# A change to a kernel

A Trainium2 kernel in raw Bass. Each change is traced through the code before it is run; then its result is given, and at the end why.

## The inputs

From the reference program:

~~~python
D_MODEL = 1024
BATCH = 1
SEQ = 256
DEPTH = 2
GRID_W = 64
NA_HEADS = 8
NA_HEAD_DIM = 64
NA_WIDTH = NA_HEADS * NA_HEAD_DIM
NA_KH_MAX = 8
NA_KW = 16
FN_GROUPS = 8
FN_GROUP_DIM = 64
FN_WIDTH = FN_GROUPS * FN_GROUP_DIM
LRU_BLOCKS = 8
LRU_BLOCK_DIM = 64
LRU_WIDTH = LRU_BLOCKS * LRU_BLOCK_DIM
LRU_C = 8.0
CONV_W = 4
CONV_PAD_LEFT = 2
N_BRANCH = 3
BRANCH_WIDTH = 512
SPLITS = [NA_WIDTH, 2 * NA_WIDTH, 3 * NA_WIDTH, 3 * NA_WIDTH + FN_WIDTH,
          3 * NA_WIDTH + FN_WIDTH + LRU_WIDTH, 3 * NA_WIDTH + FN_WIDTH + 2 * LRU_WIDTH]
IN_COLS = 3 * NA_WIDTH + FN_WIDTH + 2 * LRU_WIDTH + N_BRANCH * D_MODEL
D_FF = 3 * D_MODEL
N_EXPERTS = 8
TOP_K = 2
D_FF_EXPERT = D_FF // TOP_K
N_DENSE = (DEPTH + 1) // 2
N_MOE = DEPTH // 2
RMS_EPS = 1e-6
kernel_name = 'hybrid_na_fnet_rglru_moe_encoder'
_drawn_inputs = setup_inputs
def setup_inputs(seed: int = 0) -> dict:
    key = jax.random.key(seed)
    ks = jax.random.split(key, 24)
    f32 = jnp.float32
    def nrm(kk, shape, scale):
        return jax.random.normal(kk, shape, f32) * scale
    a_c = jax.random.uniform(ks[11], (DEPTH, 2, LRU_WIDTH), f32, 0.9, 0.999)
    a_base = a_c ** (1.0 / LRU_C)
    lru_lambda = jnp.log(a_base) - jnp.log1p(-a_base)
    return {
        'x': nrm(ks[0], (BATCH, SEQ, D_MODEL), 1.0),
        'norm_mix_g': 1.0 + nrm(ks[1], (DEPTH, D_MODEL), 0.02),
        'w_in': nrm(ks[2], (DEPTH, D_MODEL, IN_COLS), D_MODEL ** -0.5),
        'b_in': nrm(ks[3], (DEPTH, IN_COLS), 0.02),
        'na_rpb': nrm(ks[4], (DEPTH, NA_HEADS, 2 * NA_KH_MAX - 1, 2 * NA_KW - 1), 0.02),
        'conv_w': nrm(ks[5], (DEPTH, CONV_W, LRU_WIDTH), CONV_W ** -0.5),
        'conv_b': nrm(ks[6], (DEPTH, LRU_WIDTH), 0.02),
        'lru_wa': nrm(ks[7], (DEPTH, 2, LRU_BLOCKS, LRU_BLOCK_DIM, LRU_BLOCK_DIM), LRU_BLOCK_DIM ** -0.5),
        'lru_ba': nrm(ks[8], (DEPTH, 2, LRU_WIDTH), 0.02),
        'lru_wx': nrm(ks[9], (DEPTH, 2, LRU_BLOCKS, LRU_BLOCK_DIM, LRU_BLOCK_DIM), LRU_BLOCK_DIM ** -0.5),
        'lru_bx': nrm(ks[10], (DEPTH, 2, LRU_WIDTH), 0.02),
        'lru_lambda': lru_lambda,
        'w_branch': nrm(ks[12], (DEPTH, N_BRANCH, BRANCH_WIDTH, D_MODEL), BRANCH_WIDTH ** -0.5),
        'w_out': nrm(ks[13], (DEPTH, D_MODEL, D_MODEL), D_MODEL ** -0.5),
        'norm_ffn_g': 1.0 + nrm(ks[14], (DEPTH, D_MODEL), 0.02),
        'ffn_w_gu': nrm(ks[15], (N_DENSE, D_MODEL, 2 * D_FF), D_MODEL ** -0.5),
        'ffn_w_down': nrm(ks[16], (N_DENSE, D_FF, D_MODEL), D_FF ** -0.5),
        'router_w': nrm(ks[17], (N_MOE, D_MODEL, N_EXPERTS), D_MODEL ** -0.5),
        'moe_w_gu': nrm(ks[18], (N_MOE, N_EXPERTS, D_MODEL, 2 * D_FF_EXPERT), D_MODEL ** -0.5),
        'moe_w_down': nrm(ks[19], (N_MOE, N_EXPERTS, D_FF_EXPERT, D_MODEL), D_FF_EXPERT ** -0.5),
        'final_g': 1.0 + nrm(ks[20], (D_MODEL,), 0.02),
    }
def setup_inputs(seed=0):
    import zlib
    import numpy as np
    out = dict(_drawn_inputs(seed))
    spreads = {}
    factors = {'na_rpb': 14.599, 'lru_ba': 26.001, 'lru_bx': 7.631, 'final_g': 8.692}
    for name, (base, spread) in spreads.items():
        noise = np.random.default_rng([zlib.crc32(name.encode()), seed]).standard_normal(out[name].shape)
        drawn = base * np.exp(spread * noise) if base else spread * noise
        out[name] = __import__('jax').numpy.asarray(drawn.astype(out[name].dtype))
    for name, factor in factors.items():
        out[name] = (out[name] * factor).astype(out[name].dtype)
    return out
~~~

## The kernel

This version passes the check below. Parts that the changes do not touch are left out, as marked.

~~~python
import math
from contextlib import ExitStack
import numpy as np
import concourse.bass as bass
from concourse import mybir
F32 = mybir.dt.float32
F32R = mybir.dt.float32r
U32 = mybir.dt.uint32
I32 = mybir.dt.int32
ALU = mybir.AluOpType
ACT = mybir.ActivationFunctionType
AX_X = mybir.AxisListType.X
GELU_C = math.sqrt(2 / math.pi)
P = 128
SEQ, D = 256, 1024
TT = SEQ // P
KC = D // P
GRID_W = 64
# ... lines 19 to 21 left out
BR = 512
BC = BR // P
IN_COLS = 3 * BR + BR + 2 * BR + 3 * D
D_FF = 3 * D
E, FE = 8, D_FF // 2
SCALE = HD ** -0.5
EPS = 1e-6
NEG = -1e30
BT_SLOTS = ROWS + 2
# ... lines 31 to 37 left out
UF, UX, Q, K, V, UG = 3, 4, 0, 1, 2, 5
GROUPS = [UF, UX, Q, K, V, UG] + list(range(6, 12))
GATE0 = 6
U_IN = 4 * len(GROUPS)
BRANCHES = [(dg, k) for dg in range(2) for k in (1, 2, 0)]
# ... lines 43 to 48 left out
U_EX = 12 * FE_STEPS
BASE_MIX = [0, U_MIX + U_FF]
BASE_FF = U_MIX
BASE_MOE = 2 * U_MIX + U_FF
# ... lines 53 to 59 left out
def constants():
# ... lines 61 to 70 left out
    col = i % GRID_W
# ... lines 72 to 78 left out
        at = C_DFT + t * SEQ
# ... lines 80 to 85 left out
def build(nc, x, norm_mix_g, w_in, b_in, rpb, conv_w, conv_b, lru_wa, lru_ba, lru_wx, lru_bx,
          lru_lambda, w_branch, w_out, norm_ffn_g, ffn_w_gu, ffn_w_down, router_w, moe_w_gu,
          moe_w_down, final_g, consts, out):
    with ExitStack() as ctx:
        def sb(name, shape, dt=F32):
            return ctx.enter_context(nc.sbuf_tensor(name, shape, dt))
        def sem(name):
            return ctx.enter_context(nc.semaphore(name))
        raw = sb("raw", [P, RAW, UNIT])
        w_hi = sb("w_hi", [P, RH, UNIT], F32R)
        w_lo = sb("w_lo", [P, RH, UNIT], F32R)
        h = sb("h", [P, TT, D])
        xh = sb("xh", [P, KC, SEQ], F32R)
        xl = sb("xl", [P, KC, SEQ], F32R)
        yh = sb("yh", [P, 3 * BC, SEQ], F32R)
# ... lines 101 to 106 stand in the diff
        xrow = gflat[:, 2 * D:3 * D]
        xt_full = gflat[:, 4 * D:6 * D]
        xt_3d = xt_full.rearrange("p (c s) -> p c s", c=KC)
        silu_t = gflat[:, 3 * D:4 * D]
        weighted = gflat[:, 5 * D:5 * D + P]
        prod_t = gflat[:, 4 * D:5 * D]
        W = BC * SEQ
        N_BIAS, N_UX = HEADS * BT_SLOTS * GRID_W, BC * (SEQ + 4)
# ... lines 115 to 117 left out
        q_t, k_t, conv_t = (a.rearrange("p (c s) -> p c s", c=BC) for a in (q_t, k_t, conv_t))
# ... lines 119 to 121 left out
        row = sb("row", [P, D])
# ... lines 123 to 125 left out
        col = sb("col", [P, 192])
        col2 = sb("col2", [P, 120])
# ... lines 128 to 139 left out
        hn_rows = nc.dram_tensor("hn_rows", (SEQ, D), F32, kind="Internal").ap()
        eps_t = sb("eps_t", [P, 1])
        g_rows = p_t[0:KC, 0, 0, 0:P]
        g_col = col[:, 184:184 + KC]
        ps = ctx.enter_context(nc.psum_tensor("ps", [P, 8, 512], F32))
        ux_in = ux_t[:, :, 2:2 + SEQ]
        cflat = conv_t[:, :, :].rearrange("p c s -> p (c s)")
        ident = cst[:, C_ID:C_ID + P]
        tri = cst[:, C_TRI:C_TRI + P]
        ones = cst[:, C_ONE:C_ONE + P]
        NB = IN_COLS // P
        O_CW = 2 * NB
        O_CB = O_CW + 2 * 4 * BC
        O_BA = O_CB + 2 * BC
# ... lines 154 to 160 stand in the diff
        smax, nmax, rsum, rrec = (small[:, 184 + 4 * i:188 + 4 * i].rearrange("p (b h) -> p b h", b=2) for i in range(4))
        logit = small[:, 16:32].rearrange("p (t e) -> p t e", t=TT)
        top8 = small[:, 32:48].rearrange("p (t e) -> p t e", t=TT)
        oh1 = small[:, 48:64].rearrange("p (t e) -> p t e", t=TT)
        oh2 = small[:, 64:80].rearrange("p (t e) -> p t e", t=TT)
# ... lines 166 to 172 left out
        ss_half, rms_bias = col[:, 184:186], col[:, 186:188]
# ... lines 174 to 178 left out
        yhf = yh[:, :, :].rearrange("p c s -> p (c s)")
        ylf = yl[:, :, :].rearrange("p c s -> p (c s)")
        xhf = xh[:, :, :].rearrange("p c s -> p (c s)")
        xlf = xl[:, :, :].rearrange("p c s -> p (c s)")
        raw_full = [sem(f"raw_full{i}") for i in range(RAW)]
        mix_full = [sem(f"mix_full{i}") for i in range(RAW_MOE - RAW)]
        hi_done, lo_done, unit_used = sem("hi_done"), sem("lo_done"), sem("unit_used")
        g_in, g_turned, g_ok0 = sem("g_in"), sem("g_turned"), sem("g_ok0")
        first_h, first_l = sem("first_h"), sem("first_l")
        ident_in, const_in, vec_in, rw_in = sem("ident_in"), sem("const_in"), sem("vec_in"), sem("rw_in")
        x_in = [sem(f"x_in{t}") for t in range(TT)]
        bias_in = [sem(f"bias_in{hp}") for hp in range(HEADS // 2)]
        wlru_in, row_in = sem("wlru_in"), sem("row_in")
        vec_t, col_ok, lam_act, col2_ok, zeroed = sem("vec_t"), sem("col_ok"), sem("lam_act"), sem("col2_ok"), sem("zeroed")
        eps_ok, bias_ok = sem("eps_ok"), sem("bias_ok")
        h_ready, squares, rms_ok, normed = sem("h_ready"), sem("squares"), sem("rms_ok"), sem("normed")
        xt_ps, xh_ok, xl_ok, acc_first = sem("xt_ps"), sem("xh_ok"), sem("xl_ok"), sem("acc_first")
        evac_a, evac_d = sem("evac_a"), sem("evac_d")
        f1_ps, ut_a, ut_d, f2_ps, yb_full, yb_h, yb_l = sem("f1_ps"), sem("ut_a"), sem("ut_d"), sem("f2_ps"), sem("yb_full"), sem("yb_h"), sem("yb_l")
        conv_ok, lru_ps, lru_tanh, lru_dec, mult_in, mult_ok, scanned = (
            sem("conv_ok"), sem("lru_ps"), sem("lru_tanh"), sem("lru_dec"), sem("mult_in"), sem("mult_ok"), sem("scanned"))
# ... lines 200 to 206 stand in the diff
            sem("xt_a"), sem("xt_d"), sem("lg_ps"), sem("g_first"), sem("lg_d"), sem("w2_ok"), sem("mask_ok"), sem("comb_ok"), sem("pos_ps"),
            sem("cnt_ps"), sem("cnt_ok"))
        gw_ok = sem("gw_ok")
        rows_out, token_ok, row_ps, row_ok, xr_in = sem("rows_out"), sem("token_ok"), sem("row_ps"), sem("row_ok"), sem("xr_in")
        g_ok, gth_ps, xgh_ok, xgl_ok, gt_ps, gt_ok, slot_zero, ysh_ok, ysl_ok, sc_ps, sc_add = (
            sem("g_ok"), sem("gth_ps"), sem("xgh_ok"), sem("xgl_ok"), sem("gt_ps"), sem("gt_ok"), sem("slot_zero"),
            sem("ysh_ok"), sem("ysl_ok"), sem("sc_ps"), sem("sc_add"))
        half_down, half_sq, half_ok = sem("half_down"), sem("half_sq"), sem("half_ok")
        out_ok, stored = sem("out_ok"), sem("stored")
# ... lines 216 to 221 stand in the diff
            return l * sum(which) + sum(which[:n + 1])
        def ff_count(p, e, s):
            return 2 * FF_STEPS + E * FE_STEPS * p + FE_STEPS * e + s + 1
        def at_count(p, s):
            return E * FE_STEPS * p + s + 1
# ... lines 227 to 260 left out
        def _(sp):
            def load(base, k, src, i=0, per=0):
# ... lines 263 to 265 left out
                if u >= ring:
                    sp.wait_ge(lo_done, i * per + (u - ring + 1))
# ... lines 268 to 286 left out
            def load_vectors():
                sp.dma_start(rows_in[0:2 * NB, 0, :], b_in.rearrange("l (j p) -> (l j) p", p=P)).then_inc(vec_in, 16)
# ... lines 289 to 336 left out
            def experts(p):
                base = BASE_MOE + p * E * U_EX
# ... lines 339 to 369 left out
        def _(pool):
            def load_row(src, offset, read=None, count=0):
                if read is not None:
                    pool.wait_ge(read, count)
                pool.dma_start(row[:, :], bass.AP(src.tensor, offset, [[0, P], [1, D]])).then_inc(row_in, 16)
            def mask_tables(l, hp):
# ... lines 376 to 378 left out
                m = cst[:, C_MASK:C_MASK + GRID_W].unsqueeze(1).to_broadcast([P, n, GRID_W])
                pool.tensor_tensor(bias_t[:, n * hp:n * hp + n, :], bias_t[:, n * hp:n * hp + n, :], m,
                                   ALU.add).then_inc(bias_ok, 1)
            def mixer(l):
# ... lines 383 to 389 stand in the diff
            mixer(1)
            load_row(final_g, 0, normed, 2 * TT * 4)
            for t in range(TT):
                pool.wait_ge(normed, 2 * (TT * 3 + t + 1))
# ... lines 394 to 400 left out
        def _(act):
# ... lines 402 to 406 left out
            def hi(base, k, i=0, per=0):
# ... lines 408 to 410 left out
                act.wait_ge(arrived, 16 * (per // ring) * i + count)
                if u >= RH:
                    act.wait_ge(unit_used, i * per + last_reader(u))
                act.activation(halves(u)[0], src, ACT.Copy).then_inc(hi_done, 1)
# ... lines 415 to 419 left out
            def last_norm(t):
# ... lines 421 to 426 left out
                act.activation(rms[:, t:t + 1], ss[:, t:t + 1], ACT.Sqrt, scale=1.0 / D,
                               bias=rms_bias[:, t:t + 1]).then_inc(rms_ok, 1)
            def norm(n, t):
# ... lines 430 to 435 left out
                act.activation(rms[:, t:t + 1], ss[:, t:t + 1], ACT.Sqrt, scale=1.0 / D,
                               bias=eps_t[:, 0:1]).then_inc(rms_ok, 1)
# ... lines 438 to 440 left out
            def first_hi(t, pairs):
                act.wait_ge(g_ok0, 1)
                for r in pairs:
                    act.wait_ge(xt_ps, 2 * t + r // 2 + 1)
                    for c in (2 * r, 2 * r + 1):
                        ins = act.activation(xh[:, c, P * t:P * t + P], first_turned(t, c), ACT.Copy,
                                             scale=g_col[:, c:c + 1])
                    ins.then_inc(first_h, 1)
            def norm_hi(n, t, b):
                act.wait_ge(xt_ps, 4 * n + 2 * t + b + 1)
                act.activation(xh[:, 4 * b:4 * b + 4, P * t:P * t + P],
                               ps[:, 4 + 2 * t + b, :].rearrange("p (c s) -> p c s", c=4), ACT.Copy).then_inc(xh_ok, 1)
            def enter(n, B):
# ... lines 454 to 457 left out
                hi(B, 2)
                norm_hi(n, 0, 0)
                hi(B, 3)
                norm_hi(n, 0, 1)
# ... lines 462 to 467 stand in the diff
                    first_loads()
                    norm_table(0)
                    norm(0, 0)
                    hi(B, 0)
# ... lines 472 to 481 left out
                for k in range(U_MIX):
                    if l == 0 and k == 4:
                        act.wait_ge(col_ok, 1)
                        link(act.activation(lam_w[:, 0, :], col[:, O_LAM:O_LAM + 16], ACT.Abs))
                        act.activation(lam_w[:, 1, :], lam_w[:, 0, :], ACT.Exp, scale=-1.0).then_inc(lam_act, 1)
# ... lines 487 to 490 left out
                    if k <= U_IN and k % 4 == 0 and n >= 0 and ACT_EVACS[n]:
                        g = GROUPS[n]
                        act.wait_ge(unit_used, group_end(l, n))
                        b0 = 2 * (n % 2)
                        bc = l * NB + 4 * g
                        if g == Q:
                            for m in range(2):
                                i = act.activation(q_t[:, m, :], ps[:, b0, SEQ * m:SEQ * m + SEQ], ACT.Identity,
                                                   scale=SCALE, bias=col2[:, O_BQ + 4 * l + m:O_BQ + 4 * l + m + 1])
                        elif g in (K, UX, UG):
                            for m in range(2):
                                dst = {K: k_t[:, m, :], UX: ux_t[:, m, 2:2 + SEQ],
                                       UG: ug_t[:, SEQ * m:SEQ * m + SEQ]}[g]
# ... lines 504 to 515 stand in the diff
                            i = act.activation(lru[:, 0, SEQ * m:SEQ * m + SEQ], ps[:, 4 + m, 0:SEQ], ACT.Copy)
                        i.then_inc(ut_a, 1)
                    if k == AT_F2 + 1:
                        act.wait_ge(yb_full, l + 1)
                        act.activation(yhf[:, D:2 * D], lru[:, 2, :], ACT.Copy).then_inc(yb_h, 1)
                    for d, at in ((0, AT_LF), (1, AT_LB)):
                        if k == at or k == at + 1:
# ... lines 523 to 526 left out
                            for m in range(BC):
                                o = (O_HBA, O_HBX)[g] + (2 * l + d) * BC + m
# ... lines 529 to 532 left out
                        if k == at + 2:
                            act.wait_ge(lru_tanh, 2 * (2 * l + d) + 1)
                            dst = uf_t[:, :] if d else lru[:, 2, :]
                            for m in range(BC):
                                o = (2 * l + d) * BC + m
                                i = act.activation(dst[:, SEQ * m:SEQ * m + SEQ], lru[:, 0, SEQ * m:SEQ * m + SEQ],
                                                   ACT.Tanh, scale=col2[:, O_SP + o:O_SP + o + 1],
                                                   bias=col2[:, O_SP + o:O_SP + o + 1])
                            i.then_inc(lru_dec, 1)
                        if k == at + 4:
                            act.wait_ge(lru_dec, 2 * (2 * l + d) + 1)
                            for m in range(BC):
                                o = (2 * l + d) * BC + m
                                i = act.activation(lru[:, 0, SEQ * m:SEQ * m + SEQ], lru[:, 0, SEQ * m:SEQ * m + SEQ],
                                                   ACT.Exp, scale=col2[:, O_NSP + o:O_NSP + o + 1],
                                                   bias=col2[:, O_NSP + o:O_NSP + o + 1])
# ... lines 549 to 553 left out
                    if k == AT_GELU + 2:
                        act.wait_ge(gelu_in, l + 1)
                        act.activation(lru[:, 0, :], lru[:, 0, :], ACT.Tanh, scale=GELU_C).then_inc(gelu_t, 1)
                    if k == AT_GELU + 5:
                        act.wait_ge(yc_ok, l + 1)
                        act.activation(yhf[:, 2 * D:3 * D], lru[:, 1, :], ACT.Copy, scale=0.5).then_inc(yc_h, 1)
                    j = (k - AT_ATT) // 2 if (k - AT_ATT) % 2 == 0 else -1
                    if 2 <= j < NA + 2:
# ... lines 562 to 564 left out
                        act.activation(pt_t[:, :, :].rearrange("p h s -> p (h s)"), ps[:, 7, :],
                                       ACT.Copy).then_inc(pt_ok, 1)
                    if 0 <= j < NA:
                        act.wait_ge(s_max, NA * l + j + 1)
                        for hh in range(2):
                            ins = act.activation(p_t[:, j % 2, hh, :], p_t[:, j % 2, hh, :], ACT.Exp,
                                                 bias=nmax[:, j % 2, hh:hh + 1], accum_out=rsum[:, j % 2, hh:hh + 1])
                        ins.then_inc(p_exp, 1)
                    if j >= 4 and j % 2 == 0 and j - 3 < NA:
                        hp = (j - 3) // 2
# ... lines 575 to 585 stand in the diff
            def step_hi(n, dst, i=0, per=0):
                for b in range(2):
                    act.wait_ge(prod_ok, 2 * i * per + (2 * n - 1 + b))
                    act.activation(dst[:, 512 * b:512 * b + 512], prod_t[:, 512 * b:512 * b + 512],
                                   ACT.Copy).then_inc(ah_ok, 1)
            def turned_hi():
                for t in range(TT):
                    act.wait_ge(ft_ps, t + 1)
                    act.activation(yh[:, 0:4, P * t:P * t + P], ps[:, 4 + t, :].rearrange("p (c s) -> p c s", c=4),
                                   ACT.Copy).then_inc(ah_ok, 1)
# ... lines 596 to 625 left out
            def experts(p):
# ... lines 627 to 631 left out
                def weighted_g(e):
                    act.wait_ge(g_ok, e + ((E + 1) * p + 1))
                    act.activation(gc_t[:, :, :], g_t[:, ::2, :].bitcast(F32), ACT.Copy)
                    for t in range(TT):
                        ins = act.activation(gw_t[:, t, :], g_t[:, 2 * t, :].bitcast(F32), ACT.Copy,
                                             scale=comb[:, t, bass.ds(e, 1)])
                    ins.then_inc(gw_ok, 1)
                def gather_hi(n, e):
                    for b in range(2):
                        act.wait_ge(gth_ps, e * 2 + (2 * n + b + 1))
                        act.activation(xg_h[:, 512 * b:512 * b + 512], ps[:, 6 + b, :], ACT.Copy).then_inc(xgh_ok, 1)
                def rows_hi(n, e):
                    last = n % (E + 1) == 0
                    if not last:
                        act.wait_ge(unit_used, e * U_EX + B)
                    for b in range(2):
# ... lines 648 to 651 left out
                        ins = act.activation(ys_h[:, 512 * b:512 * b + 512], ps[:, 4 + b, :], ACT.Copy,
                                             scale=slot_w)
                        ins.then_inc(ysh_ok, 1)
                def product_hi(e, s):
                    act.wait_ge(at_ps, e * FE_STEPS + at_count(p, s))
                    o = 2048 + 512 * (s % 2)
                    act.activation(yhf[:, o:o + 512], ps[:, 2 * (s % 2), :], ACT.Copy).then_inc(ah_ok, 1)
                if p == 0:
                    norm_table(3)
                    for t in range(TT):
# ... lines 662 to 665 left out
                        act.activation(xt_3d[:, 0:4, P * t:P * t + P], ps[:, 4 + 2 * t, :].rearrange("p (c s) -> p c s", c=4),
                                       ACT.Copy).then_inc(xt_a, 1)
# ... lines 668 to 684 left out
                def turn(e, last):
                    rows_hi((E + 1) * p + 1, e)
                    for k in range(AHEAD_MOE, U_EX + AHEAD_MOE):
# ... lines 688 to 697 left out
                        if k == 16 + AHEAD_MOE:
                            act.wait_ge(gt_ps, e + (E * p + 1))
                            act.activation(gt_t[:, :], ps[:, 6, 0:P], ACT.Copy).then_inc(gt_ok, 1)
                            act.activation(weighted, ps[:, 6, P:2 * P], ACT.Copy, accum_out=slot_w).then_inc(gt_ok, 1)
# ... lines 702 to 734 left out
        def _(dve):
# ... lines 736 to 741 left out
            def lo(base, k, i=0, per=0):
                u = base + k
                dve.wait_ge(hi_done, i * per + (u + 1))
                w_h, w_l = halves(u)
                dve.tensor_tensor(w_l, place(u)[0], w_h.bitcast(F32), ALU.subtract).then_inc(lo_done, 1)
            def norm(n, t):
# ... lines 748 to 754 stand in the diff
                        dve.tensor_scalar(hn[:, t, q], h[:, t, q], rinv[:, t:t + 1], None, ALU.mult).then_inc(normed, 1)
                        continue
                    dve.scalar_tensor_tensor(out=hn[:, t, q], in0=h[:, t, q], scalar=rinv[:, t:t + 1],
                                             in1=row[:, q], op0=ALU.mult, op1=ALU.mult).then_inc(out_ok if n == 4 else normed, 1)
            def first_columns():
                dve.wait_ge(g_turned, 1)
                dve.tensor_copy(g_col, ps[:, 3, 0:KC]).then_inc(g_ok0, 1)
                dve.wait_ge(g_ok0, 1)
            def first_lo(t, pairs):
                for r in pairs:
                    dve.wait_ge(first_h, 4 * t + r + 1)
                    for c in (2 * r, 2 * r + 1):
                        at = (slice(None), c, slice(P * t, P * t + P))
# ... lines 768 to 770 left out
            def norm_lo(n, t, b):
                dve.wait_ge(xh_ok, 4 * (n - 1) + 2 * t + b + 1)
                at = (slice(None), slice(4 * b, 4 * b + 4), slice(P * t, P * t + P))
                dve.tensor_tensor(xl[at], ps[:, 4 + 2 * t + b, :].rearrange("p (c s) -> p c s", c=4),
                                  xh[at].bitcast(F32), ALU.subtract).then_inc(xl_ok, 1)
# ... lines 776 to 797 left out
            def set_up_columns():
                dve.wait_ge(const_in, 16)
                dve.wait_ge(vec_t, 1)
                dve.tensor_copy(col[:, 0:2 * NB], ps[:, 4, 0:2 * NB])
                link(dve.tensor_copy(col[:, 2 * NB:N_COL], ps[:, 5, 0:N_COL - 2 * NB]))
                dve.tensor_scalar(col2[:, O_HBA:O_HBA + 32], col[:, O_BA:O_BA + 32], 0.5, None, ALU.mult)
# ... lines 804 to 811 stand in the diff
                link(dve.tensor_scalar(lam_w[:, 2, :], lam_w[:, 1, :], 2.0, None, ALU.add))
                link(dve.reciprocal(lam_w[:, 2, :], lam_w[:, 2, :]))
                link(dve.tensor_tensor(lam_w[:, 2, :], lam_w[:, 2, :], lam_w[:, 1, :], ALU.mult))
                link(dve.tensor_tensor(lam_w[:, 3, :], lam_w[:, 2, :], lam_w[:, 2, :], ALU.mult))
                link(dve.tensor_scalar(lam_w[:, 4, :], lam_w[:, 3, :], 1.0 / 19, None, ALU.mult))
                for odd in range(17, 1, -2):
                    link(dve.scalar_tensor_tensor(out=lam_w[:, 4, :], in0=lam_w[:, 4, :], scalar=1.0 / odd,
                                                  in1=lam_w[:, 3, :], op0=ALU.add, op1=ALU.mult))
                link(dve.scalar_tensor_tensor(out=lam_w[:, 4, :], in0=lam_w[:, 4, :], scalar=1.0, in1=lam_w[:, 2, :],
                                              op0=ALU.add, op1=ALU.mult))
                link(dve.scalar_tensor_tensor(out=lam_w[:, 4, :], in0=lam_w[:, 4, :], scalar=2.0, in1=lam_w[:, 5, :],
                                              op0=ALU.mult, op1=ALU.add))
                dve.tensor_scalar(col2[:, O_SP:O_SP + 16], lam_w[:, 4, :], 4.0, None, ALU.mult)
                dve.tensor_scalar(col2[:, O_NSP:O_NSP + 16], lam_w[:, 4, :], -4.0, None, ALU.mult).then_inc(col2_ok, 1)
            def mixer(l):
# ... lines 827 to 841 left out
                for k in range(U_MIX):
# ... lines 843 to 846 left out
                    n = k // 4 - 1
                    if k <= U_IN and k % 4 == 0 and n >= 0 and DVE_EVACS[n]:
                        g = GROUPS[n]
                        dve.wait_ge(unit_used, group_end(l, n))
# ... lines 851 to 857 stand in the diff
                                i = dve.tensor_tensor(dst, ps[:, b0 + t, :], row[:, off:off + BR], ALU.add)
                            i.then_inc(evac_d, 1)
                        else:
                            for m in range(2, 4):
                                src = ps[:, b0 + 1, SEQ * (m - 2):SEQ * (m - 2) + SEQ]
                                if g == Q:
                                    i = dve.tensor_scalar(q_t[:, m, :], src, col[:, bc + m:bc + m + 1], SCALE,
                                                          ALU.add, ALU.mult)
# ... lines 866 to 871 left out
                            i.then_inc(evac_d, 1)
                    if AT_CONV <= k < AT_CONV + 4:
                        tap = k - AT_CONV
                        if tap == 0:
                            dve.wait_ge(evac_a, evacs(ACT_EVACS, l, 1))
                            dve.wait_ge(evac_d, evacs(DVE_EVACS, l, 1))
# ... lines 878 to 897 left out
                    if k == AT_F2:
# ... lines 899 to 910 left out
                        dve.tensor_tensor(half[:, :, 1:P], half[:, :, 1:P], sines[:, :, 1:P],
                                          ALU.add).then_inc(yb_full, 1)
# ... lines 913 to 917 left out
                    if 0 <= j < NA:
# ... lines 919 to 924 left out
                        bias = bias_t[:, 2 * hp * BT_SLOTS:2 * (hp + 1) * BT_SLOTS, :]\
# ... lines 926 to 944 left out
                    for d, at in ((0, AT_LF), (1, AT_LB)):
                        t_buf = uf_t[:, :] if d else lru[:, 2, :]
                        if k == at + 5:
# ... lines 948 to 951 left out
                            dve.scalar_tensor_tensor(out=t_3d, in0=ux_in, scalar=1.0, in1=t_3d,
                                                     op0=ALU.add, op1=ALU.mult).then_inc(mult_in, 1)
# ... lines 954 to 957 left out
                        if k == at + 7:
                            first = SEQ - 1 if d else 0
# ... lines 960 to 965 left out
                        if k == at + 8:
                            if d:
                                dve.tensor_tensor_scan(t_buf[:, ::-1], lru[:, 0, ::-1], lru[:, 1, ::-1], 0.0,
                                                       ALU.mult, ALU.add).then_inc(scanned, 1)
                            else:
                                dve.tensor_tensor_scan(t_buf, lru[:, 0, :], lru[:, 1, :], 0.0,
                                                       ALU.mult, ALU.add).then_inc(scanned, 1)
                    if k == AT_GELU + 0:
                        dve.wait_ge(scanned, 2 * l + 2)
                        dve.wait_ge(evac_a, evacs(ACT_EVACS, l, 5))
                        dve.wait_ge(evac_d, evacs(DVE_EVACS, l, 5))
# ... lines 977 to 984 left out
                    if k == AT_GELU + 4:
                        dve.wait_ge(gelu_t, l + 1)
                        dve.scalar_tensor_tensor(out=lru[:, 1, :], in0=lru[:, 0, :], scalar=1.0, in1=lru[:, 2, :],
                                                 op0=ALU.add, op1=ALU.mult).then_inc(yc_ok, 1)
                    if k == AT_GELU + 7:
                        dve.wait_ge(yc_h, l + 1)
                        dve.scalar_tensor_tensor(out=ylf[:, 2 * D:3 * D], in0=lru[:, 1, :], scalar=0.5,
                                                 in1=yhf[:, 2 * D:3 * D].bitcast(F32), op0=ALU.mult,
                                                 op1=ALU.subtract).then_inc(yc_l, 1)
                    nb = (k - U_IN) // 2 - 1
                    if U_IN < k <= U_IN + U_BR and (k - U_IN) % 2 == 0:
                        dg, br = BRANCHES[nb]
# ... lines 997 to 1026 stand in the diff
            def product(n, b_u, u_end, i=0, per=0, units=0):
                dve.wait_ge(unit_used, i * units + u_end)
                if n > 1:
                    dve.wait_ge(al_ok, 2 * i * per + 2 * (n - 1))
                for b in range(2):
                    dve.wait_ge(silu_ok, 2 * i * per + (2 * n - 1 + b))
                    dve.tensor_tensor(prod_t[:, 512 * b:512 * b + 512], ps[:, b_u + b, :],
                                      silu_t[:, 512 * b:512 * b + 512], ALU.mult).then_inc(prod_ok, 1)
            def step_lo(n, i=0, per=0, at=0):
                for b in range(2):
                    dst = slice(at + 512 * b, at + 512 * b + 512)
                    dve.wait_ge(ah_ok, 2 * i * per + (2 * n - 1 + b))
                    dve.tensor_tensor(ylf[:, dst], prod_t[:, 512 * b:512 * b + 512], yhf[:, dst].bitcast(F32),
# ... lines 1040 to 1076 left out
            def experts(p):
# ... lines 1078 to 1105 left out
                def scatter_add(n, e, qs=range(4)):
                    for q in qs:
                        half, t = q // 2, q % 2
                        dve.wait_ge(sc_ps, e * 4 + (4 * (n - 1) + q + 1))
                        dve.tensor_tensor(h[:, t, 512 * half:512 * half + 512], ps[:, (6, 7, 4, 5)[q], :],
                                          h[:, t, 512 * half:512 * half + 512], ALU.add).then_inc(sc_add, 1)
# ... lines 1112 to 1176 left out
                dve.tensor_scalar(rms_bias, ss_half, 1.0 / D, EPS, ALU.mult, ALU.add).then_inc(half_ok, 1)
# ... lines 1178 to 1183 left out
            def top_two(t):
# ... lines 1185 to 1191 left out
                dve.scalar_tensor_tensor(out=mask[:, t, 0:E], in0=number, scalar=idxf[:, t, 0:1], in1=oh2[:, t, :],
                                         op0=ALU.is_equal, op1=ALU.add).then_inc(mask_ok, 1)
# ... lines 1194 to 1225 left out
        def _(pe):
            mm = pe.matmul
            def mm3(dst, ah, al, bh, bl, first, last):
                mm(dst, ah, bh, start=first, stop=False, skip_group_check=True)
                mm(dst, ah, bl, start=False, stop=False, skip_group_check=True)
                return mm(dst, al, bh, start=False, stop=last, skip_group_check=True)
            def split(base, k, i=0, per=0):
                u = base + k
                pe.wait_ge(lo_done, i * per + (u + 1))
                return halves(u)
            def unit_columns(base, k, r, banks, xs, width, i=0, per=0, last=None):
                wh, wl = split(base, k, i, per)
                for kk in range(2):
                    for m in range(4):
                        at = width * m
                        dst = ps[:, banks + at // 512, at % 512:at % 512 + width]
                        c = 2 * r + kk
                        o = 512 * kk + P * m
                        ins = mm3(dst, wh[:, o:o + P], wl[:, o:o + P], xs[0][:, width * c:width * c + width],
                                  xs[1][:, width * c:width * c + width],
# ... lines 1246 to 1260 stand in the diff
                    c = 2 * r + kk
                    ins = mm3(ps[:, bank, :], xh[:, c, P * t:P * t + P], xl[:, c, P * t:P * t + P],
                              wh[:, 512 * kk:512 * kk + 512], wl[:, 512 * kk:512 * kk + 512],
                              first=(c == 0), last=(c == KC - 1))
                if t == TT - 1:
                    ins.then_inc(unit_used, 1)
            def tile_wide(base, k, a_h, a_l, t, first, last, i=0, per=0):
                wh, wl = split(base, k, i, per)
                for half in range(2):
                    ins = mm3(ps[:, 4 + 2 * t + half, :], a_h[:, P * t:P * t + P], a_l[:, P * t:P * t + P],
                              wh[:, 512 * half:512 * half + 512], wl[:, 512 * half:512 * half + 512],
                              first=first, last=last)
# ... lines 1273 to 1316 left out
            def mixer(l):
                B = BASE_MIX[l]
                if l == 0:
                    pe.wait_ge(g_in, 16)
                    pe.transpose(ps[:, 3, 0:KC], g_rows, ident[0:KC, 0:KC]).then_inc(g_turned, 1)
# ... lines 1322 to 1328 left out
                for k in range(4, U_MIX - 4):
                    if l == 0 and k == 4:
# ... lines 1331 to 1333 left out
                        pe.transpose(ps[:, 5, 0:n], rows_in[0:n, 1, :], ident[0:n, 0:n]).then_inc(vec_t, 1)
# ... lines 1335 to 1337 left out
                    if k == AT_F1:
                        pe.wait_ge(evac_d, evacs(DVE_EVACS, l, 0))
# ... lines 1340 to 1374 left out
                    if 0 <= j < NA:
                        hp, t = UNITS_ATT[j]
                        if j == 0:
                            pe.wait_ge(evac_a, evacs(ACT_EVACS, l, 3))
                            pe.wait_ge(evac_d, evacs(DVE_EVACS, l, 4))
# ... lines 1380 to 1399 left out
                    if 2 <= j < NA + 2:
# ... lines 1401 to 1403 left out
                        for hh in range(2):
                            for kt in range(TT):
                                at = SEQ * hh + P * kt
                                ins = pe.transpose(ps[:, 7, at:at + P], p_t[:, j % 2, hh, P * kt:P * kt + P], ident)
                        ins.then_inc(pt_ps, 1)
                    if k < U_IN:
                        n, r = k // 4, k % 4
                        if r == 0:
                            if n >= 2:
                                pe.wait_ge(evac_a, evacs(ACT_EVACS, l, n - 2))
# ... lines 1414 to 1419 stand in the diff
                        nb, r = (k - U_IN) // 2, (k - U_IN) % 2
                        dg, br = BRANCHES[nb]
                        n = len(GROUPS) + nb
                        if r == 0:
                            pe.wait_ge(evac_a, evacs(ACT_EVACS, l, n - 2))
                            pe.wait_ge(evac_d, evacs(DVE_EVACS, l, n - 2))
# ... lines 1426 to 1437 stand in the diff
                B = BASE_FF
                first_tokens(1, B, 0)
                for k in range(4, 8):
                    unit_tokens(B, k, k - 4, 2)
                def turn_product():
                    for t in range(TT):
                        pe.wait_ge(prod_ok, t + 1)
                        for m in range(4):
                            ins = pe.transpose(ps[:, 4 + t, P * m:P * m + P], prod_t[:, 512 * t + P * m:512 * t + P * m + P],
                                               ident)
                        ins.then_inc(ft_ps, 1)
                def gate_up(B, n, i=0, per=0):
# ... lines 1450 to 1535 left out
            def experts(p):
# ... lines 1537 to 1540 left out
                def gate_up(k0, s, e, ks=range(8)):
                    for k in ks:
# ... lines 1543 to 1551 left out
                        for kk in range(2):
                            c = 2 * (k % 4) + kk
                            ins = mm3(ps[:, 2 * (s % 2) + k // 4, :], xg_h[:, P * c:P * c + P], xg_l[:, P * c:P * c + P],
                                      wh[:, 512 * kk:512 * kk + 512], wl[:, 512 * kk:512 * kk + 512],
                                      first=(c == 0), last=(c == KC - 1))
# ... lines 1557 to 1570 left out
                def last_down(k0):
                    pe.wait_ge(al_ok, (E - 1) * FE_STEPS + ff_count(p, 0, FE_STEPS - 1))
                    for half in range(2):
                        for k in range(4):
# ... lines 1575 to 1577 left out
                            ins = mm3(ps[:, 4 + half, :], yhf[:, o:o + P], ylf[:, o:o + P], wh[:, q], wl[:, q],
                                      first=False, last=(k == 3))
# ... lines 1580 to 1585 left out
                def turn(e, last):
# ... lines 1587 to 1594 left out
                    pe.transpose(ps[:, 6, P:2 * P], gw_t[:, :, :].rearrange("p t s -> p (t s)"), ident).then_inc(gt_ps, 1)
# ... lines 1596 to 1649 left out
~~~

## The check

Each version is built for the chip and then run in the instruction-level simulator with its race detector on. The run must end, and the outputs must be finite and agree with the reference within bounds. A version can fail by a data race, a semaphore race, a deadlock, NaN or inf, wrong values, a read of memory that it has not written, or a refusal by the build. The simulator fills memory that was never written with NaN and refuses most reads of bytes that still belong to an earlier tile.

## Change 1, to the kernel above

~~~diff
--- before.py
+++ after.py
@@ -101,6 +101,7 @@
         yl = sb("yl", [P, 3 * BC, SEQ], F32R)
         gates = sb("gates", [P, 3 * KC, SEQ])
         gflat = gates[:, :, :].rearrange("p c s -> p (c s)")
+        by_token = gflat.rearrange("p (t n) -> p t n", t=TT)
         hn = gflat[:, 0:TT * D].rearrange("p (t d) -> p t d", t=TT)
         junk = gflat[:, TT * D:2 * TT * D].rearrange("p (t d) -> p t d", t=TT)
         rows_in = gflat[:, 5 * D:5 * D + 2 * P].rearrange("p (a b) -> p a b", a=2)
@@ -154,7 +155,7 @@
         O_BX = O_BA + 4 * BC
         O_LAM = O_BX + 4 * BC
         N_COL = O_LAM + 4 * BC
-        O_SP, O_NSP, O_HBA, O_HBX, O_BQ, O_GB = 0, 16, 32, 48, 64, 72
+        O_SP, O_NSP, O_HBA, O_HBX, O_BQ = 0, 16, 32, 48, 64
         lam_w = small[:, 96:192].rearrange("p (a b) -> p a b", a=6)
         ss, rms, rinv = small[:, 0:2], small[:, 2:4], small[:, 4:6]
         table_in = small[:, 6:7]
@@ -200,7 +201,7 @@
         gelu_in, gelu_t, yc_ok, yc_h, yc_l = sem("gelu_in"), sem("gelu_t"), sem("yc_ok"), sem("yc_h"), sem("yc_l")
         s_ps, s_max, p_exp, p_norm, pt_ps, pt_ok, av_ps, ya_h, ya_l = (
             sem("s_ps"), sem("s_max"), sem("p_exp"), sem("p_norm"), sem("pt_ps"), sem("pt_ok"), sem("av_ps"), sem("ya_h"), sem("ya_l"))
-        merged, mh_ok, ml_ok = sem("merged"), sem("mh_ok"), sem("ml_ok")
+        seeded, merged, mt_ps, mh_ok, ml_ok = sem("seeded"), sem("merged"), sem("mt_ps"), sem("mh_ok"), sem("ml_ok")
         ft_ps = sem("ft_ps")
         silu_ok, prod_ok, ah_ok, al_ok, at_ps = sem("silu_ok"), sem("prod_ok"), sem("ah_ok"), sem("al_ok"), sem("at_ps")
         xt_a, xt_d, lg_ps, g_first, lg_d, w2_ok, mask_ok, comb_ok, pos_ps, cnt_ps, cnt_ok = (
@@ -216,6 +217,8 @@
         dve_link, act_link = sem("dve_link"), sem("act_link")
         ACT_EVACS = [g not in (UF, V) for g in GROUPS] + [False] * len(BRANCHES)
         DVE_EVACS = [g < GATE0 for g in GROUPS] + [True] * len(BRANCHES)
+        def gate_columns(g):
+            return slice(512 * (g - GATE0), 512 * (g - GATE0) + 512)
         def group_end(l, n):
             return BASE_MIX[l] + (4 * (n + 1) if n < len(GROUPS) else U_IN + 2 * (n + 1 - len(GROUPS)))
         def evacs(which, l, n):
@@ -383,7 +386,12 @@
                 load_row(b_in, l * IN_COLS + 2 * BR, normed, 2 * TT * (2 * l + 1))
                 for hp in range(HEADS // 2):
                     mask_tables(l, hp)
-                load_row(norm_ffn_g, l * D, evac_d, evacs(DVE_EVACS, l, GROUPS.index(V)))
+                for j in range(3):
+                    if j:
+                        load_row(b_in, l * IN_COLS + BR * GATE0 + D * j, seeded, 6 * l + 2 * j)
+                    else:
+                        load_row(b_in, l * IN_COLS + BR * GATE0, evac_d, evacs(DVE_EVACS, l, GROUPS.index(V)))
+                load_row(norm_ffn_g, l * D, seeded, 6 * l + 6)
             pool.memset(ux_t[:, :, :], 0.0).then_inc(zeroed, 1)
             mixer(0)
             load_row(norm_mix_g, D, normed, 2 * TT * 2)
@@ -462,6 +470,14 @@
                 norm(n, 1)
                 for b in range(2):
                     norm_hi(n, 1, b)
+            def seed(l, j):
+                n = len(GROUPS) - 6 + j
+                act.wait_ge(row_in, 16 * (6 * l + 2 + j // 2))
+                act.wait_ge(evac_a, evacs(ACT_EVACS, l, n - 2))
+                act.wait_ge(evac_d, evacs(DVE_EVACS, l, n - 2))
+                for t in range(TT):
+                    ins = act.activation(ps[:, 2 * (n % 2) + t, :], row[:, BR * (j % 2):BR * (j % 2) + BR], ACT.Copy)
+                ins.then_inc(seeded, 1)
             def mixer(l):
                 B = BASE_MIX[l]
                 if l == 0:
@@ -504,12 +520,11 @@
                                 i = act.activation(dst, ps[:, b0, SEQ * m:SEQ * m + SEQ], ACT.Identity,
                                                    bias=col[:, bc + m:bc + m + 1])
                         else:
-                            for m in range(4):
-                                gb = col2[:, O_GB + 24 * l + 4 * (g - GATE0) + m:O_GB + 24 * l + 4 * (g - GATE0) + m + 1]
-                                i = act.activation(gates[:, 4 * (g - GATE0) + m, :],
-                                                   ps[:, b0 + m // 2, SEQ * (m % 2):SEQ * (m % 2) + SEQ],
-                                                   ACT.Tanh, scale=0.5, bias=gb)
+                            for t in range(TT):
+                                i = act.activation(by_token[:, t, gate_columns(g)], ps[:, b0 + t, :], ACT.Tanh, scale=0.5)
                         i.then_inc(evac_a, 1)
+                    if 22 <= k < U_IN and k % 4 == 2:
+                        seed(l, (k - 22) // 4)
                     if k == AT_F1:
                         act.wait_ge(f1_ps, l + 1)
                         for m in range(2):
@@ -575,11 +590,11 @@
                         act.wait_ge(av_ps, NA * l + j - 2)
                         act.activation(yh[:, hp, :], ps[:, 6, 0:SEQ], ACT.Copy).then_inc(ya_h, 1)
                     for dg in range(2):
-                        if k == U_IN + 6 * (dg + 1) + 1:
-                            for b in range(2):
-                                act.wait_ge(merged, 4 * l + 2 * dg + b + 1)
-                                at = 1024 * dg + 512 * b
-                                act.activation(xhf[:, at:at + 512], gflat[:, at:at + 512],
+                        if k == U_IN + 6 * (dg + 1) + (3, 2)[dg]:
+                            for t in range(TT):
+                                act.wait_ge(mt_ps, TT * (2 * l + dg) + t + 1)
+                                act.activation(xh[:, 4 * dg:4 * dg + 4, P * t:P * t + P],
+                                               ps[:, (4, 0)[dg] + t, :].rearrange("p (c s) -> p c s", c=4),
                                                ACT.Copy, scale=0.5).then_inc(mh_ok, 1)
                     if RH <= k + AHEAD < U_MIX:
                         hi(B, k + AHEAD)
@@ -748,7 +763,7 @@
                 dve.wait_ge(rms_ok, TT * n + t + 1)
                 link(dve.reciprocal(rinv[:, t:t + 1], rms[:, t:t + 1]))
                 if t == 0 and n:
-                    dve.wait_ge(row_in, 16 * {1: 2, 2: 3, 3: 5, 4: 6}[n])
+                    dve.wait_ge(row_in, 16 * {1: 5, 2: 6, 3: 11, 4: 12}[n])
                 for half in range(2):
                     q = slice(512 * half, 512 * half + 512)
                     if n == 0:
@@ -804,8 +819,6 @@
                 for l in range(2):
                     dve.tensor_scalar(col2[:, O_BQ + 4 * l:O_BQ + 4 * l + 4], col[:, l * NB + 4 * Q:l * NB + 4 * Q + 4],
                                       SCALE, None, ALU.mult)
-                    dve.tensor_scalar(col2[:, O_GB + 24 * l:O_GB + 24 * l + 24],
-                                      col[:, l * NB + 4 * GATE0:l * NB + 4 * GATE0 + 24], 0.5, None, ALU.mult)
                 dve.tensor_scalar(lam_w[:, 5, :], col[:, O_LAM:O_LAM + 16], -1.0, 0.0, ALU.mult, ALU.max).then_inc(col_ok, 1)
             def set_up_decay():
                 dve.wait_ge(lam_act, 1)
@@ -851,7 +864,7 @@
                         b0 = 2 * (n % 2)
                         bc = l * NB + 4 * g
                         if g in (UF, V):
-                            dve.wait_ge(row_in, 16 * (3 * l + 1))
+                            dve.wait_ge(row_in, 16 * (6 * l + 1))
                             for t in range(TT):
                                 dst = uf_t[:, BR * t:BR * t + BR] if g == UF else v_t[:, t, :]
                                 off = BR if g == UF else 0
@@ -997,30 +1010,30 @@
                         n = len(GROUPS) + nb
                         dve.wait_ge(unit_used, group_end(l, n))
                         dve.wait_ge(evac_a, evacs(ACT_EVACS, l, n))
-                        for b in range(2):
-                            at = br * 2048 + 1024 * dg + 512 * b
-                            i = dve.scalar_tensor_tensor(out=gflat[:, at:at + 512], in0=gflat[:, at:at + 512],
-                                                         scalar=1.0, in1=ps[:, 2 * (n % 2) + b, :],
+                        a, b, c = (slice(D * i + 512 * dg, D * i + 512 * dg + 512) for i in range(3))
+                        q = (a, b, c)[br]
+                        for t in range(TT):
+                            i = dve.scalar_tensor_tensor(out=by_token[:, t, q], in0=by_token[:, t, q],
+                                                         scalar=1.0, in1=ps[:, 2 * (n % 2) + t, :],
                                                          op0=ALU.add, op1=ALU.mult)
                         i.then_inc(evac_d, 1)
                         if nb % 3 == 2:
                             dve.wait_ge(evac_d, evacs(DVE_EVACS, l, n))
-                            for b in range(2):
-                                at = 1024 * dg + 512 * b
-                                i = dve.tensor_tensor(gflat[:, 2048 + at:2048 + at + 512], gflat[:, 2048 + at:2048 + at + 512],
-                                                      gflat[:, 4096 + at:4096 + at + 512], ALU.add)
+                            for t in range(TT):
+                                i = dve.tensor_tensor(by_token[:, t, a], by_token[:, t, a], by_token[:, t, b], ALU.add)
+                            i.then_inc(merged, 1)
+                        elif nb % 3 == 1:
+                            dve.wait_ge(evac_d, evacs(DVE_EVACS, l, n))
+                            for t in range(TT):
+                                i = dve.tensor_tensor(by_token[:, t, b], by_token[:, t, b], by_token[:, t, c], ALU.add)
                             link(i)
-                            for b in range(2):
-                                at = 1024 * dg + 512 * b
-                                dve.tensor_tensor(gflat[:, at:at + 512], gflat[:, at:at + 512],
-                                                  gflat[:, 2048 + at:2048 + at + 512], ALU.add).then_inc(merged, 1)
                     for dg in range(2):
-                        if k == U_IN + 6 * (dg + 1) + 1:
-                            for b in range(2):
-                                dve.wait_ge(mh_ok, 4 * l + 2 * dg + b + 1)
-                                at = 1024 * dg + 512 * b
-                                dve.scalar_tensor_tensor(out=xlf[:, at:at + 512], in0=gflat[:, at:at + 512], scalar=0.5,
-                                                         in1=xhf[:, at:at + 512].bitcast(F32), op0=ALU.mult,
+                        if k == U_IN + 6 * (dg + 1) + (3, 2)[dg]:
+                            for t in range(TT):
+                                at = (slice(None), slice(4 * dg, 4 * dg + 4), slice(P * t, P * t + P))
+                                dve.wait_ge(mh_ok, TT * (2 * l + dg) + t + 1)
+                                dve.scalar_tensor_tensor(out=xl[at], in0=ps[:, (4, 0)[dg] + t, :].rearrange("p (c s) -> p c s", c=4),
+                                                         scalar=0.5, in1=xh[at].bitcast(F32), op0=ALU.mult,
                                                          op1=ALU.subtract).then_inc(ml_ok, 1)
                     if RH <= k + AHEAD < U_MIX:
                         lo(B, k + AHEAD)
@@ -1246,15 +1259,22 @@
                                   first=(c == 0 and at % 512 == 0), last=(last == c))
                 ins.then_inc(unit_used, 1)
                 return ins
-            def unit_tokens(base, k, r, banks, i=0, per=0):
+            def unit_tokens(base, k, r, banks, i=0, per=0, ah=xh, al=xl, c0=0, last=KC - 1, seed=False):
                 wh, wl = split(base, k, i, per)
                 for kk in range(2):
                     for t in range(TT):
                         c = 2 * r + kk
-                        ins = mm3(ps[:, banks + t, :], xh[:, c, P * t:P * t + P], xl[:, c, P * t:P * t + P],
+                        ins = mm3(ps[:, banks + t, :], ah[:, c0 + c, P * t:P * t + P], al[:, c0 + c, P * t:P * t + P],
                                   wh[:, 512 * kk:512 * kk + 512], wl[:, 512 * kk:512 * kk + 512],
-                                  first=(c == 0), last=(c == KC - 1))
+                                  first=(c == 0 and not seed), last=(c == last))
                 ins.then_inc(unit_used, 1)
+            def turn_merged(l, dg):
+                pe.wait_ge(merged, 2 * l + dg + 1)
+                for t in range(TT):
+                    for c in range(4):
+                        at = 512 * dg + P * c
+                        ins = pe.transpose(ps[:, (4, 0)[dg] + t, P * c:P * c + P], by_token[:, t, at:at + P], ident)
+                    ins.then_inc(mt_ps, 1)
             def unit_tokens_tile(base, k, r, bank, t):
                 wh, wl = split(base, k)
                 for kk in range(2):
@@ -1414,6 +1434,10 @@
                                 pe.wait_ge(evac_d, evacs(DVE_EVACS, l, n - 2))
                         if GROUPS[n] in (UF, V):
                             unit_tokens(B, k, r, 2 * (n % 2))
+                        elif GROUPS[n] >= GATE0:
+                            if r == 0:
+                                pe.wait_ge(seeded, 6 * l + n - len(GROUPS) + 7)
+                            unit_tokens(B, k, r, 2 * (n % 2), seed=True)
                         else:
                             unit_columns(B, k, r, 2 * (n % 2), (xhf, xlf), SEQ, last=KC - 1)
                     elif k < U_IN + U_BR:
@@ -1426,12 +1450,15 @@
                             if dg == 0:
                                 y_ok, count = ((ya_l, 4 * l + 4), (yb_l, l + 1), (yc_l, l + 1))[br]
                                 pe.wait_ge(y_ok, count)
-                        unit_columns(B, k, r, 2 * (n % 2), (yhf[:, 1024 * br:1024 * br + 1024], ylf[:, 1024 * br:1024 * br + 1024]),
-                                     SEQ, last=BC - 1)
+                        if k == U_IN + 8:
+                            turn_merged(l, 0)
+                        unit_tokens(B, k, r, 2 * (n % 2), ah=yh, al=yl, c0=BC * br, last=BC - 1)
                     else:
                         r = k - U_IN - U_BR
-                        if r % 2 == 0:
-                            pe.wait_ge(ml_ok, 4 * l + r // 2 + 1)
+                        if r == 0:
+                            pe.wait_ge(ml_ok, 4 * l + 2)
+                        if r == 2:
+                            turn_merged(l, 1)
                         unit_wide(B, k, xh[:, r, :], xl[:, r, :], TT, r == 0, False)
                 last_wide(B, U_MIX - 4, xh[:, 4:8, :], xl[:, 4:8, :], 2 * l + 1, (ml_ok, 4 * l + 3))
             def dense():
~~~

### Trace

1. The hunks, in order.
 - `by_token` views `gflat` as [P, 2, 3072].
 - `O_GB` and its column setup go.
 - Semaphores `seeded` and `mt_ps` are new. `merged` now counts 2 per layer.
 - `gate_columns(g)` is a 512-wide slice.
 - Pool loads three gate-bias rows per layer into `row`, ahead of `norm_ffn_g`.
 - ACT's `seed(l, j)` copies `row` into PSUM banks 0/1 or 2/3.
 - The gate evacuation becomes token-major Tanh.
 - The split of the merged tile reads transposes in banks 4, 5 (dg 0) and 0, 1 (dg 1).
 - `row_in` counts change.
 - DVE's branch products and sums go token-major.
 - PE gains `seed=` in `unit_tokens`, plus `turn_merged`, and the `ml_ok` waits move.

2. Layout and arithmetic. Gate group g covers columns `512 * (g - GATE0)`. The DVE slice is `D * i + 512 * dg`, so branch br, half dg is group 6 + 2·br + dg, as before. Tanh(0.5·(x + b)) with b seeded equals the old scale 0.5 with bias 0.5·b. The branch product uses `c0=BC * br`, c = 0..3, `last=BC - 1`: four contraction chunks, started at c == 0. The arithmetic agrees.

3. Does a matmul with start=False really add onto an ACT write? The Trainium skill's PSUM page says engine writes leave `has_written` alone, and that such a matmul adds only where the bit is already set. Group 6 uses banks 0, 1, last written by V (n=4) through `unit_tokens`, all 512 columns. Group 7 uses banks 2, 3, last written by UG (n=5). There `first=(c == 0 and at % 512 == 0)` clears the bank once, and both 256-column halves are then written, so all bits are set. Groups 8 to 11 follow groups that never clear. On the printed lines the seeds survive. The ACT writes are fp32, which is legal in PSUM.

4. The `row_in` counts. Layer 0 loads: V/UF bias 1, gate j=0 2, j=1 3, j=2 4, `norm_ffn_g` 5, then `norm_mix_g` 6. Layer 1: 7, 8, 9, 10, 11, and `final_g` 12. The DVE waits `{1: 5, 2: 6, 3: 11, 4: 12}` and `16 * (6 * l + 1)` match. Seed j waits 6l + 2 + j//2, which is loads 2, 2, 3, 3, 4, 4 for j = 0..5. These agree.

5. How many seeds run? The guard is `if 22 <= k < U_IN and k % 4 == 2: seed(l, (k - 22) // 4)`. `GROUPS` holds 6 + 6 = 12 entries, so `U_IN = 4 * len(GROUPS)` is 48. The trips are k = 22, 26, 30, 34, 38, 42 and 46, giving j = 0, 1, 2, 3, 4, 5 and 6. That is seven seeds for six gate groups. The seventh has n = 12, the first branch group, and writes banks 0, 1.

6. Can the seventh proceed? It waits `row_in` 16·(6l + 5), the `norm_ffn_g` load, which Pool issues after `seeded` reaches 6l + 6. In layer 0 six seeds supply that. It also waits the evacuations of group 10, done at k = 44. So it runs, and `seeded` ends layer 0 at 7. There is no hang here.

7. What does seed 6 meet in layer 0? PE at k = 48, nb = 0, starts group 12 in banks 0, 1 after waiting `evacs(..., n - 2)` and `y_ok`; it never waits for `seeded`. One possible order is through `lo_done` of unit 48, whose ACT conversion is issued at k = 48 − AHEAD. AHEAD is not printed, nor is AT_F2 behind `yb_l`. Whether this pair is ordered stays open.

8. Layer 1 counts. Every consumer assumes six per layer.
 - PE before group 6 waits `6 * l + n - len(GROUPS) + 7` = 7, already true from layer 0. The wait no longer covers layer 1's seed 0, though `lo_done` might.
 - Pool waits `seeded, 6 * l + 2 * j`: for j = 1 that is 8, meant to follow seeds 0 and 1. The real count is 7 at entry, so 8 arrives after seed 0 alone.

9. Follow that load. Pool then issues the DMA of bias j=1 into all of `row`. ACT's seed 1 at k = 26 waits `row_in` 16·8, met by the bias j=0 load, and reads `row[:, 512:1024]`. Nothing holds the DMA back until that read, since Pool's printed path has only the `seeded` wait, and seed 1 waits for nothing the DMA does. The write and the read overlap in the same bytes, unordered. A landed DMA would also seed the wrong bias.

10. The same happens at j = 2 (wait 10, met after seed 2, while seed 3 still reads) and at `norm_ffn_g` (wait 12, met after seed 4, while seed 5 still reads). `row_in` itself stays unambiguous: the load behind 10 follows seed 2, which waited 16·9, so the row loads do not overlap each other.

11. `turn_merged`, dg 0. PE at U_IN + 8 waits `merged` 2l + 1, given by DVE at U_IN + 6 after all three branches. Those needed `ya_l` 4l + 4, `yb_l` and `yc_l`, so the mixer's earlier results are finished. ACT and DVE read banks 4, 5 at U_IN + 9, and PE's `ml_ok, 4 * l + 2` precedes `unit_wide`'s reuse. That closes.

12. `turn_merged`, dg 1. Banks 0, 1 were last evacuated for nb = 4, before `merged` 2l + 2. PE's step r = 2 and ACT's U_IN + 14 line up with no cycle. The inside of `last_wide`, which waits from `ml_ok` 4l + 3, is left out, so its per-token order cannot be checked.

13. DVE sums: `b += c` waits `evac_d` for group n and ends in `link(i)`. `a += b` waits `evac_d` again and its last tile increments `merged`. ACT reads PSUM only after `mt_ps`. These are ordered.

14. Weighing. The guard's seventh trip shifts `seeded` by one. The certain consequence is in layer 1, where the bias-row DMA into `row` is unordered with ACT's seed reading it. Layer 0's extra PSUM write against PE is a possible earlier conflict in the same class. Wrong numbers would be secondary. The forecast is a data race.

Verdict before the run: it fails with a data race (chance of passing: 4 in 100).

### Result

The version failed with a data race.

~~~text
PsumBankConflict: PSUM bank conflict (core 0): PE WRITE(ps) and the earlier Activation WRITE(ps) both use PSUM bank 0, partitions 0-31, and nothing orders them: the earlier instruction is Activation instruction #363 and engine PE is only synchronized with Activation instructions through #362.
Prior Instruction I-1992 : ACT Activation wait:S[evac_d]>=17 out=[dt.float32@ps_set:[[4096, 128], [1, 512]]] in=[dt.float32@row_set:[[1024, 128], [1, 512]], 0, 1, 0] func=ActivationFunctionType.Copy 
Current Instruction I-7821 :  PE Matmult wait:S[lo_done]>=165 out=[dt.float32@ps_set:[[4096, 128], [1, 512]]] in=[dt.float32r@w_hi_set:[[4096, 128], [1, 512]], dt.float32r@xh_set:[[2048, 128], [1, 128]]] start_tensor_calc=False stop_tensor_calc=False tile_size=(128, 128) tile_position=(0, 0) 
~~~

## Trying a fix

Steps 5 and 8 hold this fault. The Activation write to bank 0, with `evac_d` >= 17, is layer 1's seed 0. The PE matmul, with `lo_done` >= 165, opens group 6; its `seeded` wait of 7 was met in layer 0. Ending the guard at `U_IN - 2` leaves six seeds.

~~~diff
--- before.py
+++ after.py
@@ -524,5 +524,5 @@
                                 i = act.activation(by_token[:, t, gate_columns(g)], ps[:, b0 + t, :], ACT.Tanh, scale=0.5)
                         i.then_inc(evac_a, 1)
-                    if 22 <= k < U_IN and k % 4 == 2:
+                    if 22 <= k < U_IN - 2 and k % 4 == 2:
                         seed(l, (k - 22) // 4)
                     if k == AT_F1:
~~~

The guard admits k = 22 to 42, j = 0 to 5, so `seeded` ends layer 0 at 6 and every 6l count in PE and Pool names its own layer's seed. The bank conflict, the early loads into `row` and the stray write of group 12 all go. No count or space is added. What remains is a fault hidden behind this one, most likely in the left-out order of `last_wide` against the per-token `ml_ok`; a pass is likely. Chance of passing: 88 in 100.

The patched version passed the check.

The pass confirms that six seeds a layer satisfy the check; the patched version was not run on a chip. The patch cures the fault: layer 1's wait for 7 is now met by its own seed 0. It gives up nothing, since the dropped trip seeded no gate group. A test of `j` inside `seed` would do as well. The forecast's doubt about `last_wide` rested on left-out lines, and no fault showed there.

## Why change 1 failed

The rule comes from the message: two engines may not use one PSUM bank and the same partitions unordered. Before the change no seed existed; the bias went in at evacuation, and no printed Activation line wrote into these banks.

A chip could be harmed (not run): the Trainium skill's PSUM page has a TensorE write and a ScalarE write on one bank and quadrant at the same time raise `PSUM_COLLISION`. A seed landing after the matmul would also overwrite its partial sum.

The trace in hindsight. The forecast of a data race was right. Step 5 decided it, counting seven seeds, and step 8 named the exact wait that is met too early: "already true from layer 0".

Step 8 left that pair at "though `lo_done` might" cover it; the message shows that it does not. Step 14 then looked at another pair: "The certain consequence is in layer 1, where the bias-row DMA" is not the reported one.

Step 7's layer 0 doubt rested on the unprinted AHEAD and AT_F2; the run reached layer 1 without reporting it. The row races of steps 9 and 10 recount correctly, but no run shows them; in the patched version six seeds a layer make those Pool waits cover both readers. Step 12 left the inside of `last_wide` open, and the patched version passed with it.

To carry over. When a new loop guard issues semaphore increments, list its trips and compare them with the per-layer stride in every wait: one extra increment is carried into the next layer, where a wait for its first increment is already met.
